# A change to a kernel

A Trainium2 kernel in raw Bass. Each change is traced through the code before it is run; then its result is given, and at the end why.

## The inputs

From the reference program:

~~~python
D_MODEL = 1024
BATCH = 1
SEQ = 256
DEPTH = 2
N_META = 16
BLOCK = 128
PAD = BLOCK - N_META
ROPE_THETA = 10000.0
NORM_EPS = 1e-6
MASK_VALUE = -1e30
MLA_HEADS = 8
MLA_Q_LORA = 256
MLA_KV_LORA = 128
MLA_NOPE = 64
MLA_ROPE = 32
MLA_V = 64
MLA_QK = MLA_NOPE + MLA_ROPE
SB_HEADS = 8
SB_HEAD_DIM = 64
DIFF_HEADS = 4
DIFF_HEAD_DIM = 64
DIFF_V_DIM = 2 * DIFF_HEAD_DIM
N_BRANCHES = 3
MLA_OUT = MLA_HEADS * MLA_V
SB_OUT = SB_HEADS * SB_HEAD_DIM
DIFF_QK = DIFF_HEADS * 2 * DIFF_HEAD_DIM
DIFF_OUT = DIFF_HEADS * DIFF_V_DIM
BRANCH_WIDTH = MLA_OUT + SB_OUT + DIFF_OUT
D_FF = 4 * D_MODEL
IN_SIZES = (MLA_Q_LORA, MLA_KV_LORA, MLA_ROPE,
            SB_OUT, SB_OUT, SB_OUT,
            DIFF_QK, DIFF_QK, DIFF_OUT,
            N_BRANCHES * D_MODEL)
IN_COLS = sum(IN_SIZES)
GRID_W = 64
CTX_LEN = 256
N_MIXERS = 4
MIX_RET, MIX_NAT, MIX_POOL, MIX_SWA = 0, 1, 2, 3
N_RET = len(range(MIX_RET, DEPTH, N_MIXERS))
N_NAT = len(range(MIX_NAT, DEPTH, N_MIXERS))
def setup_inputs(seed=0):
    out = dict(first_inputs(seed))
    for name, value in second_inputs(seed + 1).items():
        if name != "x":
            out[name + "_2"] = value
    return out
def setup_inputs(seed=0):
    import zlib
    import numpy as np
    out = dict(_drawn_inputs(seed))
    spreads = {}
    factors = {'ln1_g': 2.728,
     'mla_cq_norm_g': 8.0,
     'mla_ckv_norm_g': 8.0,
     'mla_q_norm_g': 8.0,
     'mla_k_norm_g': 8.0,
     'diff_q_norm_g': 5.307,
     'diff_k_norm_g': 5.942,
     'diff_lambda': 3.595,
     'diff_out_norm_g': 5.27,
     'gate_b': 8.0,
     'b_mod_2': 8.0,
     'norm_g_2': 8.0,
     'ret_gn_g_2': 8.0,
     'nat_rpb_2': 64.0,
     'final_norm_g_2': 8.575}
    for name, (base, spread) in spreads.items():
        noise = np.random.default_rng([zlib.crc32(name.encode()), seed]).standard_normal(out[name].shape)
        drawn = base * np.exp(spread * noise) if base else spread * noise
        out[name] = jnp.asarray(drawn.astype(out[name].dtype))
    for name, factor in factors.items():
        out[name] = (out[name] * factor).astype(out[name].dtype)
    return out
~~~

## The kernel

This version passes the check below. Parts that the changes do not touch are left out, as marked.

~~~python
from contextlib import ExitStack, contextmanager
import math
import numpy as np
import concourse.bass as bass
from concourse import mybir
F32 = mybir.dt.float32
F32R = mybir.dt.float32r
ACT = mybir.ActivationFunctionType
ALU = mybir.AluOpType
AX = mybir.AxisListType.X
P = 128
D = 1024
NC = D // P
NX, NM, NCTX = 256, 16, 256
T1 = NX + NM
T2 = NX + NCTX
DEPTH = 2
# ... lines 18 to 29 left out
MODT = 9 * NC
# ... lines 31 to 39 left out
C_RS = C_DS + T1
C_RS2 = C_RS + 2
C_N = C_RS2 + 1
R_COS, R_SIN, R_A, R_B, R_F, R_G = 0, 256, 512, 1024, 1536, 2048
R_WIN = 2560
R_N = R_WIN + GW
PL = 52
(P_LN1, P_LN2, P_CQ, P_CKV, P_MQ, P_MK, P_DQ, P_DK, P_LAM, P_DO, P_GB) = (0, 8, 16, 18, 19, 20, 21, 22, 23, 27, 28)
P_C = DEPTH * PL
P_BMOD = P_C + 2 * NC
P_NG = P_BMOD + DEPTH * MODT
P_GN = P_NG + DEPTH * 3 * NC
P_DEC = P_GN + RH * RV // P
P_FG = P_DEC + 2 * RH
# ... lines 54 to 63 stand in the diff
UNIT_FILLS, SPREAD_FILL = len(UNIT_FILL) + 1, (4, 9, 14, 19)
assert UNIT_FILLS + len(SPREAD_FILL) == 16
UNIT_LAG = 2
BRANCH_ORDER = ((0, 0), (0, 1), (1, 0), (0, 2), (1, 1), (1, 2)) + tuple((mp, br) for mp in (2, 3) for br in range(3))
DIFF_LEAD, DIFF_FILL = 2, (1, 2, 1, 1)
GATE_ORDER = tuple(range(2 * NC, 3 * NC)) + tuple(range(2 * NC))
def up_tile(i):
    return i + sum(f < i for f in UP_FILL)
def parts(n, cuts):
    at = (0,) + cuts + (n,)
    return [(a, b - a) for a, b in zip(at, at[1:])]
PT = 3 * 432
UR = 32
SUM_W, DK = 64, 64
# ... lines 78 to 80 left out
class Count:
    def __init__(self):
        self.static, self.reg, self.per, self.entry = 0, None, 0, 0
    def add(self, n=1):
        self.static += n
    def value(self, less=0):
        s = self.static - less
        return s if self.reg is None or not self.per else self.reg * self.per + s
    def slot(self, n, ahead=0):
        assert self.reg is None or self.per % n == 0
        return (self.static + ahead) % n
    def round(self, n):
        s = self.static // n
        return s if self.reg is None or not self.per else self.reg * (self.per // n) + s
class Lane:
# ... lines 96 to 101 left out
    def take(self, sem, n=1, lag=0):
        c = self.count(sem)
        c.add(n)
        if c.reg is not None or c.static > lag:
            self.eng.wait_ge(sem, c.value(lag))
    def settle(self, sem):
        c = self.count(sem)
        if c.reg is not None or c.static:
            self.eng.wait_ge(sem, c.value())
    @contextmanager
    def loop(self, trips, counts):
# ... lines 113 to 115 left out
        with self.eng.Fori(0, trips) as i:
            for c, per in counts:
                c.reg, c.per, c.entry = i, per, c.static
            yield i
        for c, per in counts:
            assert c.static - c.entry == per, (c.static, c.entry, per)
            c.reg, c.per = None, 0
            c.static = c.entry + per * trips
def build_program(nc, t):
    ctx = ExitStack()
    with ctx:
# ... lines 127 to 148 left out
        modv = sb("modv", DEPTH * MODT * 2)
        gsc = sb("gsc", DEPTH * 3 * NC * 2)
# ... lines 151 to 155 left out
        assert arena0 + 4 * AW <= 229368, (arena0 + 4 * AW - 229368)
        def ar(name, at, floats, dt=F32):
            assert at + floats <= AW, (name, at + floats)
# ... lines 159 to 177 left out
        assert o + 2624 <= AW - 1024
# ... lines 179 to 183 left out
        assert 42 * T1 <= outs1
# ... lines 185 to 216 left out
        sq_ready, stat_done, root_done, rs_ready, nx_ready, nhi_ready, nlo_ready = (
# ... lines 218 to 237 left out
        n_panels = t["panels"].shape[0]
        def width1(layer):
            return NX if layer == DEPTH - 1 else T1
        def wait_tiles(lane):
            for b in range(BANKS):
                k = (lane.tile.static - b + BANKS - 1) // BANKS
                if k > 0:
                    lane.eng.wait_ge(bank_free[b], k)
        def wait_tile(lane, n):
            lane.eng.wait_ge(bank_free[n % BANKS], n // BANKS + 1)
# ... lines 248 to 253 left out
        def _(sp):
# ... lines 255 to 257 left out
            for s in range(AHEAD):
                sp.dma_start(raw[:, s * PW:(s + 1) * PW], t["panels"][s, :, :]).then_inc(landed[s], 16)
            sp.dma_start(con[:, C_ROW:C_N], t["con"][:, C_ROW:C_N]).then_inc(tables_in, 16)
            for s in range(AHEAD, RAW):
                sp.dma_start(raw[:, s * PW:(s + 1) * PW], t["panels"][s, :, :]).then_inc(landed[s], 16)
            trips = n_panels // RAW - 1
            with sp.Fori(0, trips) as i:
                for s in range(RAW):
                    sp.wait_ge(panel_done, i * RAW + (s + 1))
                    sp.dma_start(raw[:, s * PW:(s + 1) * PW],
                                 t["panels"][bass.ds(i * RAW + (RAW + s), 1), :, :].rearrange("a p n -> p (a n)")).then_inc(landed[s], 16)
            for s in range(n_panels % RAW):
                sp.wait_ge(panel_done, trips * RAW + s + 1)
                sp.dma_start(raw[:, s * PW:(s + 1) * PW], t["panels"][(trips + 1) * RAW + s, :, :]).then_inc(landed[s], 16)
# ... lines 272 to 276 left out
        def _(pool):
            pool.memset(eps[:, :], EPS).then_inc(eps_set, 1)
            for s in range(2):
                pool.dma_start(modraw[:, s * PW:(s + 1) * PW], t["mod"][s, :, :]).then_inc(mod_landed[s], 16)
            pool.wait_ge(silu_c, 1)
            def mod_group(g, last=False):
                steps = 0
                def step(out, a, b, op):
                    nonlocal steps
                    if steps or not (isinstance(g, int) and g == 0):
                        pool.wait_ge(mod_step, g * MS + steps)
                    if op is ALU.mult:
                        pool.tensor_scalar(out, a, b, None, op).then_inc(mod_step, 1)
                    else:
                        pool.tensor_tensor(out, a, b, op).then_inc(mod_step, 1)
                    steps += 1
                acc = [macc[:, s * 512:(s + 1) * 512] for s in range(2)]
                for q in range(4):
                    s = q % 2
                    w = [modraw[:, s * PW + k * 512:s * PW + (k + 1) * 512] for k in range(2)]
                    c = [[cs[:, 4 * q + 2 * k + stream:4 * q + 2 * k + stream + 1] for k in range(2)] for stream in range(2)]
                    if q == 0 and not (isinstance(g, int) and g == 0):
                        pool.wait_ge(mod_done, g)
                    pool.wait_ge(mod_landed[s], g * 32 + 16 * (q // 2 + 1))
                    for k in range(2):
                        if q or k:
                            step(mprod[:, :], w[k], c[0][k], ALU.mult)
                            step(acc[0], acc[0], mprod[:, :], ALU.add)
                        else:
                            step(acc[0], w[0], c[0][0], ALU.mult)
                    for k in range(2):
                        step(w[k], w[k], c[1][k], ALU.mult)
                    if q:
                        step(acc[1], acc[1], w[0], ALU.add)
                        step(acc[1], acc[1], w[1], ALU.add)
                    else:
                        step(acc[1], w[0], w[1], ALU.add)
                    if q < 2 or not last:
                        pool.wait_ge(mod_step, g * MS + steps)
                        at = g * 4 + (q + 2)
                        src = t["mod"][at, :, :] if isinstance(at, int) else t["mod"][bass.ds(at, 1), :, :].rearrange("a p n -> p (a n)")
                        pool.dma_start(modraw[:, s * PW:(s + 1) * PW], src).then_inc(mod_landed[s], 16)
                assert steps == MS
            n_groups = DEPTH * MODT // 4
            mod_group(0)
            for g in range(1, n_groups - 1):
                mod_group(g)
# ... lines 324 to 327 left out
            mod_group(n_groups - 1, last=True)
            pool.wait_ge(bias_made, 16 * NH)
            pool.wait_ge(rs_ready, 2 * DEPTH + 5)
            pool.wait_ge(rtab_in, 32)
            def windowed(c):
                at = c % 2 * 768
                pool.wait_ge(bias_in[c % 2 * 2], 32 * (c // 2 + 1))
                pool.wait_ge(bias_in[c % 2 * 2 + 1], 32 * (c // 2 + 1))
                bb = bia[:, at:at + 768].rearrange("p (r j) -> p r j", r=12)
                pool.tensor_tensor(bb, bb, rtab[:, R_WIN:R_WIN + GW].unsqueeze(1).broadcast_to([P, 12, GW]), ALU.add).then_inc(bias_win, 1)
            for hh in range(NH):
                if hh >= 4 and hh % 2 == 0:
                    pool.wait_ge(n_mx, 4 * (hh // 2 - 1))
                for b in range(2):
                    src = t["skew"]
                    skewed = bass.AP(tensor=src.tensor, offset=((hh * 15 + 5 - b) * GW) * 127 + 63,
                                     ap=[[126, GW], [GW * 127, 6], [1, GW]])
# ... lines 345 to 350 stand in the diff
        @block.tensor
        def _(pe):
            lane = Lane(pe)
            ones, ident = con[:, C_ONES:C_ONES + P], con[:, C_ID:C_ID + P]
            def three(out, w_hi, w_lo, x_hi, x_lo, start, stop):
                pe.matmul(out, w_hi, x_hi, start=start, stop=False)
                pe.matmul(out, w_hi, x_lo, start=False, stop=False)
                return pe.matmul(out, w_lo, x_hi, start=False, stop=stop)
            def panel():
                s = lane.panel.slot(RAW)
                lane.panel.add()
                pe.wait_ge(lo_split, lane.panel.value())
                return (lambda u, n=P: whi[:, s * PW + u * P:s * PW + u * P + n],
                        lambda u, n=P: wlo[:, s * PW + u * P:s * PW + u * P + n])
# ... lines 365 to 370 left out
            def mod_group():
                b = new_bank()
                lane.take(mod_step, MS)
                for j in range(4):
                    for s in range(2):
                        o = (2 * j + s) * SUM_W
                        last = pe.matmul(bank(b, o, o + SUM_W), macc[:, s * 512 + j * P:s * 512 + (j + 1) * P], ones[:, 0:SUM_W], start=True, stop=True)
                last.then_inc(mod_done, 1)
            def first_tiles(T, w):
                banks = [new_bank() for _ in range(FIRST)]
                pans = [panel() for _ in range(FIRST)]
                def walk(k, js):
# ... lines 383 to 389 left out
                    if 0 in js:
                        lane.take(nlo_ready)
# ... lines 392 to 399 left out
            def tiles(n, x_hi, x_lo, T, w, first=False, mod_at=()):
                for i, (_, count) in enumerate(parts(n, mod_at)):
                    if i:
                        mod_group()
# ... lines 404 to 455 left out
            def residual_tiles(K, x_hi, x_lo, T, w, norm=None, mod_after=(), ready=None):
                norm = T if norm is None else norm
                u = 0
                for m in range(NC):
                    b = new_bank()
                    for k in range(K):
# ... lines 462 to 469 left out
                        elif k == K - 1:
                            last.then_inc(tile_done, 1)
                    if m in mod_after:
                        mod_group()
                if norm:
                    stats_first(norm)
                    stats_last(norm)
# ... lines 477 to 487 left out
            def up():
# ... lines 489 to 491 left out
                for i in range(2 * MH + 3):
# ... lines 493 to 497 left out
                    elif i < 2 * MH:
# ... lines 499 to 506 left out
            def units():
# ... lines 508 to 517 left out
                for u, (tens, i, rows, r) in enumerate(us):
# ... lines 519 to 527 left out
                    if u in MOD_UNIT:
                        mod_group()
# ... lines 530 to 566 left out
            for layer in range(DEPTH):
# ... lines 568 to 595 left out
                mod_group()
# ... lines 597 to 606 left out
                for hh in range(MH):
# ... lines 608 to 616 left out
                    elif hh == MH - 1:
# ... lines 618 to 631 left out
                for hh in range(SH):
# ... lines 633 to 644 left out
                    elif hh + 2 == SH:
# ... lines 646 to 655 left out
                    if hh in MOD_STICK:
                        mod_group()
# ... lines 658 to 690 left out
                    if (mp, br) == (0, 2):
                        lane.take(olo_ready, DH)
                    branch(mp, br)
                residual_tiles(NC, mhi, mlo, T, T1, ready=part_lo)
                tiles(FF1, xhi, xlo, T, T1, first=True, mod_at=MOD_TILES)
                residual_tiles(FF1, fhi, flo, T, T1, norm=T1 if layer < DEPTH - 1 else T2, mod_after=MOD_FF, ready=part_lo)
            def swiglu_pe(T, norm=None, mod=False, mod_after=()):
                tiles(2 * FF2, xhi, xlo, T, T2, first=True, mod_at=MOD_TILES2 if mod else ())
                residual_tiles(FF2, ghi, glo, T, T2, norm=norm, mod_after=mod_after, ready=part_lo)
            def block2():
                swiglu_pe(T2, mod=True, mod_after=MOD_FF2)
                tiles(16, xhi, xlo, T2, T2, first=True, mod_at=MOD_TILES_R)
                tok = [(i * P, P) for i in range(4)]
                token_tiles(1, tok, T2)
# ... lines 705 to 710 stand in the diff
                            q = (r * 4 + kk) * T2
                            k = (r * 4 + 2 + kk) * T2
                            last = pe.matmul(bank(4 + i // 2, (i % 2) * 256, (i % 2) * 256 + 256), qk2[:, k + kt * P:k + (kt + 1) * P],
                                             qk2[:, q + q0:q + q0 + NX], start=(kk == 0), stop=(kk == 1))
                    last.then_inc(r_s, 1)
                def gate_panel():
                    b = new_bank()
                    wh, wl = panel()
                    for k in range(NC):
                        last = three(bank(b), wh(k), wl(k), xhi[:, k * T2:(k + 1) * T2], xlo[:, k * T2:(k + 1) * T2], k == 0, k == NC - 1)
                    last.then_inc(panel_done, 1)
                lane.take(wide_free, 4)
                lane.take(rope_ready)
                ret_scores(0)
# ... lines 725 to 727 left out
                for r in range(RH):
# ... lines 729 to 739 left out
                    if r:
                        pe.wait_ge(r_rs, r)
                    wait_tiles(lane)
                    for c in range(4):
                        last = pe.matmul(bank(7), ones, qk2[:, (r * 4 + c) * T2:(r * 4 + c + 1) * T2], start=(c == 0), stop=(c == 3))
                    last.then_inc(r_mu, 1)
                    gate_panel()
                    lane.take(r_cen, 4)
                    for c in range(4):
                        lane.take(r_sq)
                        last = pe.matmul(bank(7), ones, sq[:, (c % 2) * T2:(c % 2) * T2 + T2], start=(c == 0), stop=(c == 3))
                        last.then_inc(r_var, 1)
                    for _ in range(3):
                        gate_panel()
# ... lines 754 to 762 stand in the diff
                    token_quarter((4, 5, 6, 7), q, tok, T2)
                wait_tiles(lane)
                def nat_scores(g):
                    c, tt = divmod(g, 2)
                    for j in range(2):
                        p0 = 64 * j
                        pe.matmul(bank(4 + g % 2 * 2 + j), qn[p0:p0 + 64, c * NX + tt * P:c * NX + (tt + 1) * P], kn[p0:p0 + 64, c * T2:(c + 1) * T2], start=True, stop=True).then_inc(n_s, 1)
                def nat_values(g):
                    c, tt = divmod(g, 2)
                    pe.wait_ge(n_pt, 2 * g + 2)
                    if tt == 0 and c >= 2:
                        pe.wait_ge(n_lo, c - 1)
                    for i in range(4):
                        for j in range(2):
# ... lines 777 to 787 left out
                assert lane.tile.slot(BANKS) in (N_TR, N_TR + 1)
# ... lines 789 to 806 left out
                swiglu_pe(NX)
            block2()
        @block.scalar
        def _(act):
            lane = Lane(act)
            def split():
                if lane.split.reg is None and lane.split.static >= n_panels:
# ... lines 814 to 824 left out
            def panels(n, body=None, extra=(), tiles_each=1, first=0):
                trips, rest = divmod(n, 4)
                if trips:
                    with lane.loop(trips, [(lane.panel, 4), (lane.split, 4), (lane.tile, 4 * tiles_each)] + [(lane.count(s), 4 * k) for s, k in extra]) as i:
                        for j in range(4):
                            next_panel()
                            if body:
                                body(i * 4 + (first + j))
                            lane.tile.add(tiles_each)
                for j in range(rest):
                    next_panel()
                    if body:
                        body(first + trips * 4 + j)
                    lane.tile.add(tiles_each)
# ... lines 839 to 851 left out
            def norm(T, shifts=None, then=None, between=None):
                root(T)
                if then:
                    act.preload_act_table(then)
                w = T1 if shifts is None else T2
                for c in range(NC):
                    if between:
                        between(c)
                    if shifts is None:
                        lane.take(nx_ready)
                        act.activation(xhi[:, c * w:c * w + T], tmp[:, (c % 2) * T2:(c % 2) * T2 + T], ACT.Copy).then_inc(nhi_ready, 1)
                    else:
                        segs = shifts(c)
                        for c0, n, sh in segs:
                            lane.take(nx_ready)
                            last = act.activation(xhi[:, c * w + c0:c * w + c0 + n], tmp[:, (c % 2) * T2 + c0:(c % 2) * T2 + c0 + n], ACT.Identity, bias=sh)
                        last.then_inc(nhi_ready, 1)
            def residual(K, T, norm_=None, mod_after=()):
                norm_ = T if norm_ is None else norm_
                for m, (ends, inside) in enumerate(residual_tiles_of(K)):
# ... lines 872 to 877 left out
                        squares(m, norm_)
                    lane.tile.add(2 if m in mod_after else 1)
            act.wait_ge(small_in, 16)
            for m in range(NC):
                squares(m, T1)
            act.preload_act_table(ACT.Sqrt)
            act.wait_ge(eps_set, 1)
            def load_up(layer):
                act.dma_start(wuq[:, :], t["wuq"][layer, :, :]).then_inc(up_in, 16)
                act.dma_start(wukv[:, :], t["wukv"][layer, :, :]).then_inc(up_in, 16)
            load_up(0)
            for _ in range(AHEAD - 1):
                split()
            def first_chunks(c):
# ... lines 892 to 898 stand in the diff
                if layer == DEPTH - 1:
                    act.dma_start(h[:, :].rearrange("p (c n) -> p c n", c=NC)[:, :, NX:T2], t["ctx"]).then_inc(ctx_in, 16)
                T = width1(layer)
                first = lane.tile.static
                panels(3)
                for i in range(3):
                    wait_tile(lane, first + i)
                act.activation(sq[:, 0:3 * T1], cqkv[:, :], ACT.Square).then_inc(low_sq, 1)
                for _ in range(2):
                    next_panel()
                    lane.tile.add()
                if layer == 0:
                    act.wait_ge(tables_in, 16)
                lane.take(low_ps)
# ... lines 913 to 916 left out
                for i in range(2 * MH + 3):
                    lane.take(up_done)
                    b = lane.tile.slot(BANKS)
                    if i % 2 == 0:
                        if i < MH:
                            act.activation(qm[0:MQK, i * T1:(i + 1) * T1], bank(b, 0, T1, 0, MQK), ACT.Copy).then_inc(bank_free[b], 1)
                        elif i < 2 * MH:
# ... lines 924 to 1037 left out
                for hh in range(SH):
# ... lines 1039 to 1044 left out
                    elif hh + 1 == SH:
# ... lines 1046 to 1097 left out
                norm(T)
# ... lines 1099 to 1118 left out
                for i, (at, n) in enumerate(parts(FF1, MOD_TILES)):
                    lane.tile.add(i > 0)
                    panels(1, first_hidden, extra=((part_lo, 1),), first=at)
                    panels(n - 1, next_hidden, extra=((part_d, 1), (part_lo, 1)), first=at + 1)
                    hidden_hi(at + n - 1)
                if layer == DEPTH - 1:
                    act.wait_ge(ctx_in, 16)
                residual(FF1, T, T1 if layer < DEPTH - 1 else T2, MOD_FF)
                if layer + 1 < DEPTH:
                    load_up(layer + 1)
            def shifts(layer, j, T):
                def of(c):
                    at = layer * 2 * MODT + ((j * 3) * NC + c) * 2
                    return [(s * NX, NX, modv[:, at + s:at + s + 1]) for s in range(T // NX)]
                return of
            def swiglu(layer, j, T, norm_=None, mod=False, mod_after=()):
                norm(T, shifts(layer, j, T), then=ACT.Silu)
                def pair(i):
                    next_panel()
                    b = lane.tile.slot(BANKS)
                    act.activation(tmp[:, (b // 2) * T2:(b // 2) * T2 + T], bank(b, 0, T), ACT.Silu).then_inc(bank_free[b], 1)
                    lane.tile.add()
                    next_panel()
                    evacuated()
                    lane.tile.add()
                    act.activation(col(ghi, i, T2, T), sq[:, (b // 2) * T2:(b // 2) * T2 + T], ACT.Copy).then_inc(part_hi, 1)
                for part, (at, n) in enumerate(parts(2 * FF2, MOD_TILES2 if mod else ())):
                    lane.tile.add(part > 0)
                    with lane.loop(n // 4, [(lane.panel, 4), (lane.split, 4), (lane.tile, 4)]) as i:
                        pair(i * 2 + at // 2)
                        pair(i * 2 + (at // 2 + 1))
                residual(FF2, T, norm_, mod_after)
            def block2():
                lane.take(mod2_ready)
                swiglu(0, 0, T2, None, True, MOD_FF2)
                act.dma_start(rtab[:, :], t["rtab"]).then_inc(rtab_in, 16)
                norm(T2, shifts(0, 1, T2))
# ... lines 1156 to 1161 left out
                for i0 in (0, 2):
                    for i in range(8):
                        lane.tile.add(i0 * 4 + i in MOD_TILES_R)
# ... lines 1165 to 1170 left out
                    act.activation(dec[:, 512:1024], rtab[:, R_F:R_F + 512], ACT.Exp, scale=sm[:, DK + 32 + r:DK + 33 + r])
                    act.activation(tmp[:, 0:512], rtab[:, R_G:R_G + 512], ACT.Exp, scale=sm[:, DK + 36 + r:DK + 37 + r]).then_inc(r_e, 1)
                for g in range(4):
                    for _ in range(3):
                        next_panel()
                    def evacuate():
                        for tt in range(4):
                            b = lane.tile.slot(BANKS)
                            if tt % 2 == 0:
                                dst = v2[:, g * 2048 + tt * 512:g * 2048 + (tt + 1) * 512]
                                if g == 1:
                                    act.activation(dst, bank(4 + tt), ACT.Copy).then_inc(wide_free, 1)
                                else:
                                    act.activation(dst, bank(b), ACT.Copy).then_inc(bank_free[b], 1)
# ... lines 1185 to 1190 stand in the diff
                    next_panel()
                    b = lane.tile.slot(BANKS)
                    act.activation(v2[:, i * T2:(i + 1) * T2], bank(b), func).then_inc(bank_free[b], 1)
                    lane.tile.add()
                def gated_hi(i):
                    lane.take(part_d)
                    act.activation(rhi[:, i * T2:(i + 1) * T2], gated[:, :], ACT.Copy).then_inc(part_hi, 1)
                for r in range(RH):
                    if r + 1 < RH:
                        decay(r + 1)
                    for c in range(4):
                        b = lane.tile.slot(BANKS)
                        lane.take(r_o)
                        act.activation(qk2[:, (r * 4 + c) * T2:(r * 4 + c + 1) * T2], bank(b), ACT.Copy).then_inc(bank_free[b], 1)
# ... lines 1205 to 1208 left out
                        act.activation(sq[:, (c % 2) * T2:(c % 2) * T2 + T2], qk2[:, (r * 4 + c) * T2:(r * 4 + c + 1) * T2], ACT.Square).then_inc(r_sq, 1)
                    gate_in(r * 4, ACT.Copy)
                    act.wait_ge(r_var, 4 * (r + 1))
                    act.activation(rs[:, :], bank(7), ACT.Sqrt, bias=eps[:, 0:1], scale=1.0 / RV).then_inc(r_rs, 1)
                    act.preload_act_table(ACT.Silu)
                    wait_tiles(lane)
                    g0 = v2[:, r * 4 * T2:(r * 4 + 1) * T2]
                    act.activation(g0, g0, ACT.Silu).then_inc(gate_ready, 1)
                    for c in range(1, 4):
                        gate_in(r * 4 + c, ACT.Silu)
                        gated_hi(r * 4 + c - 1)
                    gated_hi(r * 4 + 3)
                    lane.tile.add(r in MOD_CORE)
                    if r + 2 < RH:
# ... lines 1223 to 1237 stand in the diff
                panels(8, k_copy)
                for _ in range(3):
                    next_panel()
                def evacuate_wide():
                    for tt in (0, 2):
                        act.activation(vn[:, tt * D:tt * D + 512], bank(4 + tt), ACT.Copy).then_inc(wide_free, 1)
                next_panel(evacuate_wide)
                def evacuate():
                    for tt in range(4):
                        b = lane.tile.slot(BANKS)
                        if tt % 2 == 0:
                            act.activation(vn[:, tt * D + 512:(tt + 1) * D], bank(b), ACT.Copy).then_inc(bank_free[b], 1)
                        lane.tile.add()
                def nat_exp(g):
# ... lines 1252 to 1277 left out
                swiglu(1, 2, NX)
# ... lines 1279 to 1281 left out
        def _(dve):
# ... lines 1283 to 1286 left out
            def split():
                if lane.split.reg is None and lane.split.static >= n_panels:
# ... lines 1289 to 1299 left out
            def panels(n, body=None, extra=(), tiles_each=1, first=0, before=None):
                def one(i):
                    next_panel(before and (lambda: before(i)))
                    if body:
                        body(i)
                    lane.tile.add(tiles_each)
                trips, rest = divmod(n, 4)
                if trips:
                    with lane.loop(trips, [(lane.panel, 4), (lane.split, 4), (lane.tile, 4 * tiles_each)] + [(lane.count(s), 4 * k) for s, k in extra]) as i:
                        for j in range(4):
                            one(i * 4 + (first + j))
                for j in range(rest):
                    one(first + trips * 4 + j)
# ... lines 1313 to 1323 left out
            def norm(T, gains, w, shifts=None, between=None):
                inverse_roots(T)
                def low(c):
                    lane.take(nhi_ready)
                    v = tmp[:, (c % 2) * T2:(c % 2) * T2 + T]
                    hi = xhi[:, c * w:c * w + T].bitcast(F32)
                    if shifts is None:
                        dve.tensor_tensor(xlo[:, c * w:c * w + T], v, hi, ALU.subtract).then_inc(nlo_ready, 1)
                    else:
                        for c0, n, sh in shifts(c):
                            last = dve.scalar_tensor_tensor(xlo[:, c * w + c0:c * w + c0 + n], v[:, c0:c0 + n], sh, hi[:, c0:c0 + n], ALU.add, ALU.subtract)
                        last.then_inc(nlo_ready, 1)
                for c in range(NC):
                    if between:
                        between(c)
                    if c >= 2:
                        lane.take(nlo_ready)
                    segs = gains(c)
                    for c0, n, g in segs:
                        if c == 0:
                            lane.take(rs_spread, len(NORM_TILES[T]) // len(segs))
                        last = dve.scalar_tensor_tensor(tmp[:, (c % 2) * T2 + c0:(c % 2) * T2 + c0 + n], h[:, c * T2 + c0:c * T2 + c0 + n], g, bank(5 if c0 < 2 * P else 7, c0, c0 + n), ALU.mult, ALU.mult)
                        last.then_inc(nx_ready, 1)
                    if c:
                        low(c - 1)
                low(NC - 1)
                lane.take(nlo_ready, 2)
# ... lines 1351 to 1356 left out
            def mod_tiles():
                g, b = lane.count(mod_done).static, lane.tile.slot(BANKS)
                lane.count(mod_done).add()
                lane.tile.add()
                dve.wait_ge(mod_done, g + 1)
                bm = par[:, P_BMOD + 4 * g:P_BMOD + 4 * g + 4].unsqueeze(2).broadcast_to([P, 4, 2])
                dve.tensor_tensor(modv[:, 8 * g:8 * g + 8].rearrange("p (m s) -> p m s", s=2),
                                  bank(b).rearrange("p (m s x) -> p m s x", s=2, x=SUM_W)[:, :, :, 0], bm, ALU.add).then_inc(bank_free[b], 1)
            def residual(K, T, update, norm_=None, mod_after=(), between=None):
                norm_ = T if norm_ is None else norm_
                for m, (ends, inside) in enumerate(residual_tiles_of(K)):
                    if m >= 2 and norm_:
                        accumulate(m - 1, norm_)
                    for e in range(ends):
# ... lines 1371 to 1373 left out
                        elif e == ends - 1 and not inside:
# ... lines 1375 to 1382 left out
                    if m in mod_after:
                        mod_tiles()
# ... lines 1385 to 1391 left out
            def decay_logs(m):
# ... lines 1393 to 1400 left out
                elif m < 5:
# ... lines 1402 to 1404 left out
                elif m == 5:
# ... lines 1406 to 1422 left out
                if scale is None:
                    dve.tensor_copy(dst, bank(b, 0, n, p0, p1)).then_inc(bank_free[b], 1)
                else:
                    dve.tensor_scalar(dst, bank(b, 0, n, p0, p1), scale, None, ALU.mult).then_inc(bank_free[b], 1)
            two = lambda v: v.rearrange("p (j n) -> p j n", j=2)
            TILES3 = ((0, 144, 128), (144, 272, 128), (416, 16, 16))
            dve.wait_ge(small_in, 16)
            for m in range(1, NC - 1):
                accumulate(m, T1)
            lane.count(sq_ready).add()
            for _ in range(AHEAD - 1):
                split()
            dve.wait_ge(const_in, 32)
            for layer in range(DEPTH):
# ... lines 1437 to 1443 stand in the diff
                for i in range(8):
                    next_panel()
                    b = lane.tile.slot(BANKS)
                    if i < 3:
                        copy(cqkv[:, i * T1:(i + 1) * T1], b)
                    elif i == 3:
                        copy(krope[64:96, :], b, None, 64, 96)
                        wait_tile(lane, lane.tile.static)
                        dve.tensor_copy(km[64:96, :].rearrange("p (h n) -> p h n", h=MH), krope[64:96, :].unsqueeze(1).broadcast_to([32, MH, T1])).then_inc(kr_ready, 1)
                    else:
                        copy(dfq[:, (i - 4) * T1:(i - 3) * T1], b)
                    lane.tile.add()
                    if i == 4:
                        if layer == 0:
# ... lines 1458 to 1460 left out
                    elif i == 6:
# ... lines 1462 to 1467 left out
                for i in range(2 * MH + 3):
                    lane.take(up_done)
                    b = lane.tile.slot(BANKS)
                    if i % 2:
                        if i < MH:
                            copy(qm[0:MQK, i * T1:(i + 1) * T1], b, None, 0, MQK)
                        elif i < 2 * MH:
# ... lines 1475 to 1489 left out
                def filler(n):
# ... lines 1491 to 1494 left out
                    elif n % 4 == 3:
                        lane.tile.add(len(QT))
                src = [(qm, i, MQK) for i in range(MH)] + [(km, i, MQK) for i in range(MH)] + [(dfq, i, P) for i in range(4)] + [(dfk, i, P) for i in range(4)]
                for u, (tens, i, rows) in enumerate(src):
# ... lines 1499 to 1510 left out
                    if u - UNIT_LAG in MOD_UNIT:
                        mod_tiles()
# ... lines 1513 to 1520 left out
                for j in range(2 * MH):
# ... lines 1522 to 1525 left out
                    elif j > 4 and j - 5 in SPREAD_FILL:
# ... lines 1527 to 1553 left out
                mod_tiles()
# ... lines 1555 to 1589 left out
                for hh in range(SH):
# ... lines 1591 to 1600 left out
                    if hh:
                        head_lo(4 + (hh - 1) // 2, 64 * ((hh - 1) % 2))
                        if hh - 1 in MOD_STICK:
                            mod_tiles()
# ... lines 1605 to 1608 left out
                if SH - 1 in MOD_STICK:
                    mod_tiles()
# ... lines 1611 to 1614 left out
                for hh in range(DH):
                    if 0 < hh < DH - 1:
                        dve.wait_ge(pt_ready, lane.count(pt_ready).static + hh)
# ... lines 1618 to 1686 left out
                norm(T, lambda c: [(0, T, par[:, L + P_LN2 + c:L + P_LN2 + c + 1])], T1)
# ... lines 1688 to 1695 left out
                for i, (at, n) in enumerate(parts(FF1, MOD_TILES)):
                    if i:
                        mod_tiles()
                    panels(1, first=at)
                    panels(n - 1, earlier_lo, extra=((part_hi, 1), (part_lo, 1)), first=at + 1)
                    hidden_lo(at + n - 1)
                lane.settle(part_lo)
                residual(FF1, T, add1, T1 if layer < DEPTH - 1 else T2, MOD_FF, between=decay_logs if layer == 0 else None)
                wait_tiles(lane)
            def mod_at(layer, j, kind):
                return layer * 2 * MODT + (j * 3 + kind) * NC * 2
            def gains2(layer, j, T):
                at = (layer * 3 + j) * NC * 2
                return lambda c: [(s * NX, NX, gsc[:, at + 2 * c + s:at + 2 * c + s + 1]) for s in range(T // NX)]
            def shifts(layer, j, T):
                at = mod_at(layer, j, 0)
                return lambda c: [(s * NX, NX, modv[:, at + 2 * c + s:at + 2 * c + s + 1]) for s in range(T // NX)]
# ... lines 1713 to 1720 left out
            def swiglu(layer, j, T, norm_=None, mod=False, mod_after=()):
                norm(T, gains2(layer, j, T), T2, shifts(layer, j, T))
                def pair(i):
                    next_panel()
                    a = lane.tile.slot(BANKS)
                    v, w_ = tmp[:, (a // 2) * T2:(a // 2) * T2 + T], sq[:, (a // 2) * T2:(a // 2) * T2 + T]
                    own(a)
                    lane.tile.add()
                    b = lane.tile.slot(BANKS)
                    def gated():
                        lane.settle(part_lo)
                        dve.tensor_tensor(w_, v, bank(b, 0, T), ALU.mult).then_inc(bank_free[b], 1)
                    next_panel(gated)
                    own(b)
                    lane.tile.add()
                    lane.take(part_hi)
                    dve.tensor_tensor(col(glo, i, T2, T), w_, col(ghi, i, T2, T).bitcast(F32), ALU.subtract).then_inc(part_lo, 1)
                    lane.count(part_lo).add()
                for part, (at, n) in enumerate(parts(2 * FF2, MOD_TILES2 if mod else ())):
                    if part:
                        mod_tiles()
                    with lane.loop(n // 4, [(lane.panel, 4), (lane.split, 4), (lane.tile, 4), (lane.count(part_hi), 2), (lane.count(part_lo), 2)]) as i:
                        pair(i * 2 + at // 2)
                        pair(i * 2 + (at // 2 + 1))
                lane.settle(part_lo)
                residual(FF2, T, add2(layer, j), norm_, mod_after)
                wait_tiles(lane)
            def block2():
# ... lines 1749 to 1761 left out
                swiglu(0, 0, T2, None, True, MOD_FF2)
                norm(T2, gains2(0, 1, T2), T2, shifts(0, 1, T2))
                for i in range(16):
                    if i in MOD_TILES_R:
                        mod_tiles()
# ... lines 1767 to 1795 left out
                    if r + 1 < RH:
                        decay_args(r + 1)
                for g in range(4):
                    for q in range(3):
                        next_panel()
                        if g == 3 and q == 0:
                            decayed(0)
                    def evacuate():
                        for tt in range(4):
                            b = lane.tile.slot(BANKS)
                            if tt % 2:
                                dst = v2[:, g * 2048 + tt * 512:g * 2048 + (tt + 1) * 512]
                                if g == 1:
                                    dve.tensor_copy(dst, bank(4 + tt)).then_inc(wide_free, 1)
                                else:
# ... lines 1811 to 1816 stand in the diff
                        rope(1)
                    elif g < 3:
                        rope(g + 1)
                    if g == 2:
                        decay_args(0)
                def ahead():
                    lane.panel.add()
                    split()
                for r in range(RH):
                    lane.tile.add(4)
                    lane.take(r_mu)
                    o_ = lambda c: qk2[:, (r * 4 + c) * T2:(r * 4 + c + 1) * T2]
                    for c in range(4):
                        dve.scalar_tensor_tensor(o_(c), bank(7), -1.0 / RV, o_(c), ALU.mult, ALU.add).then_inc(r_cen, 1)
                    if r + 1 < RH:
# ... lines 1832 to 1845 left out
                            own(b)
                        else:
                            lane.take(gate_ready)
                        lane.tile.add()
                        lane.settle(part_lo)
                        dve.tensor_tensor(gated[:, :], v2[:, i * T2:(i + 1) * T2], o_(c), ALU.mult).then_inc(part_d, 1)
                        if c < 3:
                            ahead()
                        lane.take(part_hi)
                        dve.tensor_tensor(rlo[:, i * T2:(i + 1) * T2], gated[:, :], rhi[:, i * T2:(i + 1) * T2].bitcast(F32), ALU.subtract).then_inc(part_lo, 1)
                        lane.count(part_lo).add()
                    if r in MOD_CORE:
                        mod_tiles()
                lane.settle(part_lo)
# ... lines 1860 to 1871 stand in the diff
                    for tt in (1, 3):
                        dve.tensor_copy(vn[:, tt * D:tt * D + 512], bank(4 + tt)).then_inc(wide_free, 1)
                next_panel(evacuate_wide)
                step(dve.memset(bia[:, 1536:1792], 0.0))
                def evacuate():
                    for tt in range(4):
                        b = lane.tile.slot(BANKS)
                        if tt % 2:
                            copy(vn[:, tt * D + 512:(tt + 1) * D], b, None, 0, P, 512)
                        lane.tile.add()
                def nat_low(c):
                    dve.wait_ge(n_hi, c + 1)
                    dve.tensor_tensor(nlo[:, c * NX:(c + 1) * NX], bank(N_OUT + c % 2, 0, 256), nhi[:, c * NX:(c + 1) * NX].bitcast(F32), ALU.subtract).then_inc(n_lo, 1)
                def nat_biased(g):
# ... lines 1886 to 1915 left out
                swiglu(1, 2, NX)
# ... lines 1917 to 1988 left out
def all_panels(a):
    out = []
    for l in range(DEPTH):
# ... lines 1992 to 2001 left out
    def swiglu(l, i):
        w = a["ffn_w_in_2"][l, i].reshape(D, 2, FF2, P).transpose(0, 2, 1, 3).reshape(D, -1)
        return [feature_tiles(w), feature_tiles(a["ffn_w_out_2"][l, i])]
    out += swiglu(0, 0)
# ... lines 2006 to 2008 left out
    out += swiglu(0, 1) + swiglu(1, 0)
    w = a["nat_w_qkv_2"][0]
    out += [feature_tiles(w[:, 0:1024]), feature_tiles(w[:, 1024:2048]), value_tiles(w[:, 2048:3072]), feature_tiles(a["nat_w_o_2"][0])]
    out += swiglu(1, 1)
# ... lines 2013 to 2015 left out
def parameters(a):
    par = np.zeros((P, P_N), np.float32)
    for l in range(DEPTH):
# ... lines 2019 to 2030 left out
        par[:, P_BMOD + l * MODT:P_BMOD + (l + 1) * MODT] = chunked(a["b_mod_2"][l])
# ... lines 2032 to 2040 left out
def layouts(a):
# ... lines 2042 to 2045 left out
    return {
        "panels": all_panels(a),
        "mod": np.concatenate([value_tiles(a["w_mod_2"][l]) for l in range(DEPTH)]),
        "con": con, "par": parameters(a), "rtab": rt, "rpb": rpb,
        "x": columns(x), "ctx": columns(a["ctx_2"][0]),
        "wuq": np.ascontiguousarray(a["mla_w_uq"].reshape(DEPTH, 2, P, 768).transpose(0, 2, 1, 3).reshape(DEPTH, P, 1536)),
# ... lines 2052 to 2065 left out
~~~

## The check

Each version is built for the chip and then run in the instruction-level simulator with its race detector on. The run must end, and the outputs must be finite and agree with the reference within bounds. A version can fail by a data race, a semaphore race, a deadlock, NaN or inf, wrong values, a read of memory that it has not written, or a refusal by the build. The simulator fills memory that was never written with NaN and refuses most reads of bytes that still belong to an earlier tile.

## Change 1, to the kernel above

~~~diff
--- before.py
+++ after.py
@@ -54,10 +54,9 @@
 P_N = P_FG + NC
 QT = ((0, 128), (128, 128), (256, 16))
 MOD_UNIT, MOD_STICK = (6,), (0, 6)
-MOD_FF, MOD_FF2, MOD_RET = (1,), (2,), (1,)
-MOD_TILES, MOD_TILES2, MOD_TILES_R, MOD_CORE = (4, 20), (4, 16, 28, 40), (4, 15), (0, 2)
-MOD_FF3 = (1, 5)
-assert DEPTH * 7 + 5 + 5 + 2 * 6 == DEPTH * MODT // 4
+MOD_FF, MOD_FF2, MOD_RET = (2,), (2,), (1,)
+MOD_TILES, MOD_TILES2, MOD_TILES_R, MOD_CORE = (4, 24), (4, 16, 28, 40), (4, 15), (0, 2)
+assert DEPTH * 7 + 5 + 6 + 2 * 5 + 1 == DEPTH * MODT // 4
 FIRST = 3
 UP_FILL = (3, 7, 11, 15)
 UNIT_FILL = tuple(u for u in range(1, 22) if u % 2)
@@ -345,6 +344,7 @@
                     pool.dma_start(bia[b * GW:(b + 1) * GW, (hh % 4) * 384:(hh % 4) * 384 + 384].rearrange("p (r j) -> p r j", r=6),
                                    skewed).then_inc(bias_in[hh % 4], 16)
                 if hh == 3:
+                    pool.wait_ge(nlo_ready, (2 * DEPTH + 5) * NC)
                     windowed(0)
                 if hh >= 3 and hh % 2:
                     windowed(hh // 2)
@@ -705,6 +705,7 @@
                 for q in range(4):
                     token_quarter((4, 5, 6, 7), q, tok, T2)
                 token_tiles(1, tok, T2)
+                mod_group()
                 def ret_scores(r):
                     for i, (kt, q0) in enumerate(((0, 0), (1, 0), (2, 0), (3, 0), (2, NX), (3, NX))):
                         for kk in range(2):
@@ -754,9 +755,10 @@
                     if r in MOD_CORE:
                         mod_group()
                 residual_tiles(16, rhi, rlo, T2, T2, mod_after=MOD_RET, ready=part_lo)
-                swiglu_pe(T2, mod=True, mod_after=MOD_FF3)
-                swiglu_pe(T2, mod=True, mod_after=MOD_FF3)
+                swiglu_pe(T2, mod=True, mod_after=MOD_FF2)
+                swiglu_pe(T2, mod=True, mod_after=MOD_FF2)
                 tiles(8, xhi, xlo, NX, T2, first=True)
+                mod_group()
                 tiles(8, xhi, xlo, T2, T2)
                 tok = [(i * P, P) for i in range(4)]
                 for q in range(4):
@@ -892,7 +894,7 @@
                 if c == 0:
                     act.wait_ge(const_in, 32)
                     act.activation(cs[:, :], par[:, P_C:P_C + 2 * NC], ACT.Silu).then_inc(silu_c, 1)
-                elif c == 3:
+                elif c == 1:
                     split()
             for layer in range(DEPTH):
                 norm(T1, between=first_chunks if layer == 0 else None)
@@ -1185,6 +1187,7 @@
                             lane.tile.add(g != 1)
                     next_panel(evacuate)
                     if g == 2:
+                        lane.tile.add()
                         act.wait_ge(rtab_in, 16)
                         decay(0)
                 def gate_in(i, func):
@@ -1223,15 +1226,16 @@
                         act.preload_act_table(ACT.Exp)
                 residual(16, T2, mod_after=MOD_RET)
                 lane.take(mod2_ready)
-                swiglu(0, 2, T2, mod=True, mod_after=MOD_FF3)
+                swiglu(0, 2, T2, mod=True, mod_after=MOD_FF2)
                 lane.take(mod2_ready)
-                swiglu(1, 0, T2, mod=True, mod_after=MOD_FF3)
+                swiglu(1, 0, T2, mod=True, mod_after=MOD_FF2)
                 act.dma_start(rtab[:, :], t["rtab"]).then_inc(rtab_in, 16)
                 norm(T2, shifts(1, 1, T2))
                 def q_copy(i):
                     b = lane.tile.slot(BANKS)
                     act.activation(col(qn, i, NX, NX), bank(b, 0, NX), ACT.Copy, scale=64 ** -0.5).then_inc(bank_free[b], 1)
                 panels(8, q_copy)
+                lane.tile.add()
                 def k_copy(i):
                     b = lane.tile.slot(BANKS)
                     act.activation(col(kn, i, T2, T2), bank(b), ACT.Copy).then_inc(bank_free[b], 1)
@@ -1437,7 +1441,7 @@
                 L = layer * PL
                 g1 = lambda c: [(0, T1, par[:, L + P_LN1 + c:L + P_LN1 + c + 1])]
                 def third_panel(c):
-                    if c == 4:
+                    if c == 2:
                         split()
                 norm(T1, g1, T1, between=third_panel if layer == 0 else None)
                 T = width1(layer)
@@ -1811,6 +1815,8 @@
                                     copy(dst, b, None, 0, P, 512)
                             lane.tile.add(g != 1)
                     next_panel(evacuate)
+                    if g == 2:
+                        mod_tiles()
                     if g == 0:
                         wait_tiles(lane)
                         rope(0)
@@ -1860,12 +1866,15 @@
                 residual(16, T2, add2(0, 1), mod_after=MOD_RET)
                 wait_tiles(lane)
                 modulations(0, (2,))
-                swiglu(0, 2, T2, mod=True, mod_after=MOD_FF3)
+                swiglu(0, 2, T2, mod=True, mod_after=MOD_FF2)
                 modulations(1, (0, 1))
-                swiglu(1, 0, T2, mod=True, mod_after=MOD_FF3)
+                swiglu(1, 0, T2, mod=True, mod_after=MOD_FF2)
+                norm(T2, gains2(1, 1, T2), T2, shifts(1, 1, T2))
+                panels(8)
+                mod_tiles()
+                wait_tile(lane, lane.tile.static - 1)
                 modulations(1, (2,))
-                norm(T2, gains2(1, 1, T2), T2, shifts(1, 1, T2))
-                panels(16)
+                panels(8)
                 for _ in range(3):
                     next_panel()
                 def evacuate_wide():
~~~

### Trace

1. Hunks in order.
- Constants: `MOD_FF` 1→2, `MOD_TILES` (4,20)→(4,24), `MOD_FF3` removed, new assert.
- Pool: a wait on `nlo_ready` at `hh == 3`, before `windowed(0)`.
- PE: `mod_group()` after the second `token_tiles` (retention g=2).
- PE: two swiglus use `MOD_FF2`; `mod_group()` between the two `tiles(8, ...)` of the neighbourhood part.
- ACT: first split at chunk 1 instead of 3; `lane.tile.add()` at g=2; `MOD_FF2`; `lane.tile.add()` after the q panels.
- DVE: split at chunk 2 instead of 4; `mod_tiles()` at g=2; `MOD_FF2`; `panels(16)` becomes 8, `mod_tiles()`, a `wait_tile`, `modulations(1, (2,))`, 8.

2. Group count. `MODT = 9 * NC` = 72, so 2·72/4 = 36 groups. Per layer: one plain, one `MOD_UNIT`, two `MOD_STICK`, two `MOD_TILES`, one `MOD_FF` = 7, so 14. First swiglu: 4+1 = 5, total 19. Retention: 2 (`MOD_TILES_R`) + 1 new + 2 (`MOD_CORE`) + 1 (`MOD_RET`) = 6, total 25. Two swiglus of 5: 30, then 35. After q: 36. The assert gives 14+5+6+10+1 = 36, and Pool produces exactly 36.

3. Is any modulation read before its group exists? `mod_at` is `layer*2*MODT + (j*3+kind)*NC*2`, and each group fills 8 columns, so each (layer, j) takes six groups: (0,2) is 12–17, (1,0) 18–23, (1,1) 24–29, (1,2) 30–35. `modulations(0, (2,))` runs with 25 done. `modulations(1, (0, 1))` needs at most up to 29, and exactly 30 are done when swiglu(0,2) ends. `modulations(1, (2,))` needs group 35, which now arrives after q and just before the call. The margin is nil at `modulations(1, (2,))`, but every count suffices.

4. Does `modulations(1, (2,))` read `modv` before the write lands? The Trainium skill's VectorE page warns that a same-engine read after write needs a semaphore. `mod_tiles()` ends with `.then_inc(bank_free[b], 1)`, then adds the tile. `wait_tile(lane, lane.tile.static - 1)` names that tile: n = static−1, bank n % BANKS, value n // BANKS + 1. Groups 30–34 lie within swiglu(1,0), whose last line is `wait_tiles(lane)`. All six are covered.

5. What is BANKS here? `slot` asserts `self.per % n == 0`, and loops advance the tile by 4, while wide results use `bank(4 + tt)`. Hence BANKS divides 4, and the four-tile evacuations make it 4. `panels(8)` is two trips of four, so a static slot inside the loop holds.

6. Tile agreement at retention g=2. PE order is `token_tiles(1)` (g=0), four quarters on banks 4–7 (g=1, `add(g != 1)` adds none), `token_tiles(1)` (g=2), then the mod tile. ACT adds one after `next_panel(evacuate)` at g=2; DVE calls `mod_tiles()` at the same place. The g=3 tiles stand in unprinted PE lines after `ret_scores(0)`; DVE's `if g == 3 and q == 0: decayed(0)` agrees with that. All three engines therefore shift by one before g=3.

7. Does that shift break a fixed bank? Retention outputs use `lane.tile.slot(BANKS)` on ACT; `ret_scores` uses banks 4–6 and the sums bank 7. `MOD_CORE` (0, 2) already moves the start slot between heads, so heads meet several alignments. For the neighbourhood assert `slot(BANKS) in (N_TR, N_TR + 1)`, 36 mod tiles precede it before and after the change, so its slot is unchanged.

8. Swiglu scratch under a shifted start: `tmp[(a // 2) * T2]` from the pair's first slot. Starts 0 and 1 give scratch 0 then 1; starts 2 and 3 give 1 then 0. A cut from start 1 to start 2 repeats scratch 1 in consecutive pairs. Could ACT overwrite `tmp` while DVE still reads it? ACT runs `evacuated()` before its `part_hi` copy, so its body is not printed, but that copy reads the product DVE formed from `tmp`. On the other side DVE does `lane.take(part_hi)` and `lane.settle(part_lo)` before writing `sq` again. Alternation is not what protects the buffer.

9. Deadlock at g=2? DVE waits on `mod_done` 22; PE's group 21 waits `mod_step` and a bank from the first g=2 tile. ACT frees that bank before its added tile, and Pool waits only on `mod_landed`, `mod_step` and `mod_done` 21. `rope(3)` follows on DVE after `mod_tiles()`, and PE takes `rope_ready` only after its `mod_group()`. No cycle.

10. The group after q: DVE waits on `mod_done` 36 after splitting all eight q panels. PE needs those q panels and Pool's group 35, which needs `mod_done` 35 from swiglu(1,0)'s residual. ACT frees q banks in `q_copy`. PE needs k splits only after this group.

11. The new Pool wait: `(2 * DEPTH + 5) * NC` = 72. DVE `norm` increments `nlo_ready` once per chunk, 8 a norm. Norms are 2 per layer and (0,0), (0,1), (0,2), (1,0), (1,1): nine, giving 72. The ninth norm waits on nothing Pool does later, as all of Pool's groups precede; even if group 35 is pending, DVE runs the norm first. The wait is met and is monotone.

12. Group 35 now outlives the ninth norm. Could Pool's DMA into `bia`, released by `rs_ready` ≥ 9, or `q_copy` into `qn`, hit `macc` while PE still reads it? Previously group 35 was finished inside swiglu(1,0)'s residual, before both. Only shared bytes would make this a race. The allocations are left out. The arena assert `o + 2624 <= AW - 1024` keeps what ends at `o + 2624` off the last 1024 floats, which fits `macc` (two halves of 512). No printed line shows an overlap.

13. Splits: ACT at chunk 1 waits for a landed panel; SP issued `AHEAD` of these at once. DVE at chunk 2 needs ACT's split; ACT reaches chunk 1 after `nx_ready` of chunk 0, which DVE issued already. The order stays ACT first.

14. `MOD_TILES` (4,24): assuming FF1 = 32 (`D_FF` / 128), parts (0,4), (4,20), (24,8); `panels(n - 1)` gives 3, 19, 7. Loop trips 0, 4, 1 with rest 3 each. PE, ACT and DVE all cut with the same tuple. `MOD_FF` = (2,): PE, ACT (`add(2 if ...)`) and DVE all test `m in mod_after`, and tile 2 is already used by `MOD_FF2`.

15. Does ACT see late shifts of (1,2)? It reads `modv` in swiglu(1,2)'s norm after `nx_ready`, increments that DVE issues only after step 4's completion wait.

16. Weighing: counts, tiles and waits balance on every engine. The riskiest new access is the `modv` read by `modulations(1, (2,))` right behind group 35, closed by `wait_tile(lane, lane.tile.static - 1)`. The longer life of `macc` rests on unprinted allocations. The forecast is that the version will pass.

Verdict before the run: it passes the check (chance of passing: 80 in 100).

### Result

The version passed the check. It also gave the right result on a Trainium2 chip.

## Why change 1 passed

A near version failed with a data race:

~~~text
RaceCondition: Single-core race (core 0)
READ(modv_61) without proper synchronization with prior op WRITE(modv_61) which is DVE instruction #2147, but this READ is only synchronized with DVE instructions through #2143.
Prior Instruction I-27098 : DVE TensorTensor wait:S[mod_panel_products_done]>=36 out=[dt.float32@modv_61_set+280:[[288, 128], [1, 8]]] in=[dt.float32@ps_set+512:[[4096, 128], [64, 8]], dt.float32@par_60_set+260:[[344, 128], [1, 4], [0, 2]]] op=AluOpType.add  update:S[bank_evacuated1]++1
[cut]
~~~

From that version to this one:

~~~diff
--- before.py
+++ after.py
@@ -1873,4 +1873,5 @@
                 panels(8)
                 mod_tiles()
+                wait_tile(lane, lane.tile.static - 1)
                 modulations(1, (2,))
                 panels(8)
~~~

The riskiest place is on DVE: `mod_tiles()` writes the last eight columns of `modv`, and `modulations(1, (2,))` reads `modv` straight after it. `wait_tile(lane, lane.tile.static - 1)` keeps this right. `mod_tiles()` ends in `.then_inc(bank_free[b], 1)` and advances the tile count, so `static - 1` is that tile. The wait asks for bank `n % BANKS` at `n // BANKS + 1`, which is the completion of that write.

The near version lacks only this line. Its message names the prior write: `modv_61_set+280`, eight columns, waiting for `mod_panel_products_done` ≥ 36. That is group 35, since 8·35 = 280 and `mod_tiles()` waits for g + 1 = 36. It increments `bank_evacuated1`, the kind of semaphore the added line waits on. The read was synchronized only through DVE #2143, while the write is #2147. The message does not print the reading instruction; it is likely in `modulations(1, (2,))`, whose body is left out.

The deciding rule is in the message and in the Trainium skill's VectorE page: program order on VectorE does not make a read after write safe; the page names a semaphore as a remedy. Whether the near version harms a chip is not run; this version also gave the right result on one.

The trace in hindsight. The forecast was right. Step 4 decided it: it put the read behind group 35 and closed it with the tile's completion wait. The numbers of steps 3 and 10 agree with the message: eight columns a group, so group 35 starts at column 280, and `mod_done` 36. At least two details are false but change nothing. Step 4 puts the tile count's advance after the write, while `mod_tiles()` calls `lane.tile.add()` before it; `static - 1` is the same tile either way. Step 1 calls ACT's split at chunk 1 the first, but `for _ in range(AHEAD - 1):` already runs splits before it. Recounted, the groups are 14 + 5 + 6 + 5 + 5 + 1 = 36, and the norms give 9·8 = 72. Step 12 rested on left-out allocations, step 14 assumed FF1 = 32, step 5 inferred BANKS = 4, and steps 6 and 8 met unprinted lines. The pass settles step 12's doubt about `macc` for the simulator, and the chip run gave a right result as well.

To carry over. When a VectorE write is moved directly in front of a VectorE read of the same buffer, check for a wait or an explicit drain that covers that write's completion, and for a wait compute that the awaited semaphore and value cover that write.
